# A change to a kernel

A Trainium2 kernel in raw Bass. Each change is traced through the code before it is run; then its result is given, and at the end why.

## The inputs

From the reference program:

~~~python
D_MODEL = 1024
BATCH = 1
SEQ = 1024
DEPTH = 1
DEC_BATCH = 8
DEC_SEQ = 16
PAST_LEN = 1024
CHUNK = 64
D_MIX = D_MODEL
D_ATTN = D_MIX // 2
D_POOL = D_MIX - D_ATTN
HEAD_DIM = 64
N_Q_HEADS = D_ATTN // HEAD_DIM
N_KV_HEADS = 2
Q_PER_KV = N_Q_HEADS // N_KV_HEADS
D_KV = N_KV_HEADS * HEAD_DIM
WINDOW = 128
WIN_CHUNKS = WINDOW // CHUNK
ROPE_THETA = 10000.0
POOL_WINDOWS = (2, 4, 8, 16)
N_POOL_GROUPS = len(POOL_WINDOWS)
POOL_GROUP = D_POOL // N_POOL_GROUPS
POOL_HIST = max(POOL_WINDOWS) - 1
D_IN = D_ATTN + 2 * D_KV + D_ATTN + D_POOL + D_POOL
LN_EPS = 1e-5
DN_ALPHA = (2 * DEPTH) ** 0.25
DN_BETA = (8 * DEPTH) ** -0.25
NEG_INF = -1e30
kernel_name = "hybrid_swa_sink_pool_streaming_step"
_drawn_inputs = setup_inputs
def setup_inputs(seed: int = 0) -> dict:
    key = jax.random.key(seed)
    ks = jax.random.split(key, 16)
    f32 = jnp.float32
    rows = min(WINDOW, PAST_LEN)
    nrm = lambda k, s, sc: jax.random.normal(k, s, f32) * sc
    w_in = nrm(ks[7], (DEPTH, D_MODEL, D_IN), D_MODEL ** -0.5)
    v0 = D_ATTN + D_KV
    w_in = w_in.at[:, :, v0:v0 + D_KV].multiply(DN_BETA)
    return {
        "x_prompt": nrm(ks[0], (BATCH, SEQ, D_MODEL), 1.0),
        "x_sample": nrm(ks[1], (DEC_BATCH, DEC_SEQ, D_MODEL), 1.0),
        "cache_k": nrm(ks[2], (DEPTH, DEC_BATCH, rows, N_KV_HEADS, HEAD_DIM), 1.0),
        "cache_v": nrm(ks[3], (DEPTH, DEC_BATCH, rows, N_KV_HEADS, HEAD_DIM), DN_BETA),
        "state_pool": nrm(ks[4], (DEPTH, DEC_BATCH, POOL_HIST, D_POOL), 1.0),
        "c_prompt": nrm(ks[5], (BATCH, D_MODEL), 1.0),
        "c_sample": nrm(ks[6], (DEC_BATCH, D_MODEL), 1.0),
        "w_ada": nrm(ks[8], (DEPTH, D_MODEL, 3 * D_MODEL), 0.5 * D_MODEL ** -0.5),
        "b_ada": nrm(ks[9], (DEPTH, 3 * D_MODEL), 0.02),
        "w_in": w_in,
        "attn_sinks": nrm(ks[10], (DEPTH, N_Q_HEADS), 0.5),
        "w_pool": nrm(ks[11], (DEPTH, N_POOL_GROUPS, POOL_GROUP, POOL_GROUP), POOL_GROUP ** -0.5),
        "pool_scale": 1.0 + nrm(ks[12], (DEPTH, D_POOL), 0.1),
        "w_out": nrm(ks[13], (DEPTH, D_MIX, D_MODEL), DN_BETA * D_MIX ** -0.5),
        "ln_g": 1.0 + nrm(ks[14], (DEPTH, D_MODEL), 0.05),
        "ln_b": nrm(ks[15], (DEPTH, D_MODEL), 0.02),
    }
def setup_inputs(seed=0):
    import zlib
    import numpy as np
    out = dict(_drawn_inputs(seed))
    spreads = {}
    factors = {'state_pool': 5.01, 'attn_sinks': 8.0, 'pool_scale': 8.0, 'ln_b': 2.869}
    for name, (base, spread) in spreads.items():
        noise = np.random.default_rng([zlib.crc32(name.encode()), seed]).standard_normal(out[name].shape)
        drawn = base * np.exp(spread * noise) if base else spread * noise
        out[name] = __import__('jax').numpy.asarray(drawn.astype(out[name].dtype))
    for name, factor in factors.items():
        out[name] = (out[name] * factor).astype(out[name].dtype)
    return out
~~~

## The kernel

This version passes the check below. Parts that the changes do not touch are left out, as marked.

~~~python
import concourse.bass as bass
from concourse import mybir
import numpy as np
F32 = mybir.dt.float32
F32R = mybir.dt.float32r
ALU = mybir.AluOpType
ACT = mybir.ActivationFunctionType
AX = mybir.AxisListType
P = 128
D = 1024
SEQ = 1024
NSEQ = 8
LS = 16
TOK = SEQ + NSEQ * LS
KT = D // P
TILES = TOK // P
NCH = 3
CW = TOK // NCH
PW2 = SEQ - 2 * CW
HD = 64
QB = 64
NQ = 16
WIN = 128
HIST = 15
NSP = NSEQ // 2
NSTEP = NQ + NSP
ALPHA = float(2.0 ** 0.25)
EPS = 1e-5
SCALE = HD ** -0.5
UE = HIST + SEQ
UW = UE + NSEQ * (HIST + LS)
UB = (UW + 7) // 8 * 8
ADA = [0, 2, 1, 3, 4, 5]
K_BLK, V_BLK = 0, 1
GA_BLK = [2, 3, 4, 5]
Q_BLK = [6, 7, 8, 9]
GROUPS = [3, 2, 1, 0]
U_BLK = [10 + 2 * GROUPS.index(g) for g in range(4)]
GP_BLK = [11 + 2 * GROUPS.index(g) for g in range(4)]
NBLK = 18
RAW = 4
XS = 6
KVS = 4
# ... lines 44 to 63 left out
UNITS = unit_list()
NU = len(UNITS)
BLOCK_OF = {"k": [K_BLK], "v": [V_BLK], "ga": GA_BLK, "q": Q_BLK, "u": U_BLK, "gp": GP_BLK}
def block_of(n):
    kind, j, _ = UNITS[n]
    return BLOCK_OF[kind][j] if kind in BLOCK_OF else None
LAST_UNIT = {block_of(n): n for n in range(NU) if block_of(n) is not None}
FIRST_UNIT = {block_of(n): n for n in reversed(range(NU)) if block_of(n) is not None}
LAST_PROJ = max(LAST_UNIT.values())
FREED_BY_ACT = ("v", "u", "r")
def freed_count(n):
    act = UNITS[n][0] in FREED_BY_ACT
    return act, sum((UNITS[m][0] in FREED_BY_ACT) == act for m in range(n + 1))
def count(kinds, n):
    return sum(UNITS[m][0] in kinds for m in range(n + 1))
def unit_index(kind, j, c):
    return UNITS.index((kind, j, c))
GATES = [n for n in range(NU) if UNITS[n][0] in ("ga", "gp")]
PLACES = [n for n in range(28, LAST_PROJ) if block_of(n) is not None] + [NU - 1] + [NU + m for m in range(1, 2 * TILES)]
SLOTS = {PLACES[4 * s // 3]: [s] for s in range(NSTEP + 2)}
H_ORDER = [(c, g) for pair in ((0, 1), (2, 3)) for c in range(2) for g in pair] + [(2, g) for g in range(4)]
POOL_LOW = [(0, 3), (1, 1), (1, 3), (2, 1), (2, 3)]
ACT_MADE = [(1, 2), (1, 3)]
HX_ORDER = [x for x in H_ORDER if x not in ACT_MADE]
def low_count(c, g):
    return sum((x in POOL_LOW) == ((c, g) in POOL_LOW) for x in H_ORDER[:H_ORDER.index((c, g)) + 1])
def keys_of(i):
    if i >= NQ:
        return WIN, LS
    nk = min(i + 1, 3) * QB
    return min(nk, WIN), max(nk - WIN, 0)
def seconds(i):
    return sum(keys_of(s)[1] > 0 for s in range(i + 1))
def hybrid_step(nc, x_all, cT_d, bT_d, w_ada, w_in, w_out, w_pool, pscale_d, sinkp_d, sinks_d, kcT, vc, kc_tail, vc_tail,
                histT, ln_g, ln_b, ident_d, sel_d, ebc_d, brow_d, cos_d, sin_d,
                y_out, kT_out, vT_out, upT_out, usT_out, kcT_out, vc_out):
    top = [nc.sbuf_base + 31 & ~31]
    def place(name, shape, dt=F32, at=None):
        size = 4
        for s in shape[1:]:
            size *= s
        if at is None:
            at = top[0]
            top[0] = (at + size + 31) & ~31
        return nc.alloc_sbuf_tensor_at(name, shape, dt, offset=at)
    def region(size):
        at = top[0]
        top[0] = (at + size + 31) & ~31
        return at
    r_h = region(2 * KT * TOK * 4)
    h_hi = place("h_hi", [P, KT, TOK], F32R, at=r_h)
# ... lines 115 to 120 left out
    r_q = region(4 * TOK * 4)
    qP = place("qP", [P, NQ, 4, QB], at=r_q)
    qS = place("qS", [P, NSEQ, 4, LS], at=r_q + NQ * 4 * QB * 4)
    xs = place("xs", [P, XS, D], at=r_q)
# ... lines 125 to 127 left out
    Vc = place("Vc", [P, NQ, P])
    r_p = top[0]
    assert r_q + XS * D * 4 <= r_p
    Pb = place("Pb", [P, 2, 4, 192])
    PT1 = place("PT1", [P, 512])
    PT2 = place("PT2", [P, 512])
# ... lines 134 to 165 left out
    ident = place("ident", [P, P])
# ... lines 167 to 196 left out
    proj_ps = nc.alloc_psum_tensor("proj_ps", [P, 3, 512], F32)
    s_ps = nc.alloc_psum_tensor("s_ps", [P, 2, 512], F32)
    t_ps = nc.alloc_psum_tensor("t_ps", [P, 2, 512], F32)
    o_ps = nc.alloc_psum_tensor("o_ps", [P, 512], F32)
    sem = nc.alloc_semaphore
    ld_c = sem("ld_c"); ld_id = sem("ld_id"); ld_small = sem("ld_small"); ld_cs = sem("ld_cs"); ld_brow = sem("ld_brow")
    ld_ada = [[sem(f"ld_ada{i}_{h}") for h in range(2)] for i in range(4)]
    ld_late = sem("ld_late")
    ld_x = [sem(f"ld_x{i}") for i in range(XS)]
    ld_w = [sem(f"ld_w{i}") for i in range(RAW)]
    ld_kv = [sem(f"ld_kv{i}") for i in range(KVS)]
    ld_hist = sem("ld_hist"); ld_ln = sem("ld_ln")
    ld_xf = [sem(f"ld_xf{i}") for i in range(2)]
    st_y = [sem(f"st_y{i}") for i in range(2)]
    st_u = sem("st_u"); st_misc = sem("st_misc"); st_k = sem("st_k"); st_v = sem("st_v")
    ada_done = sem("ada_done"); sel_done = sem("sel_done"); xt_done = sem("xt_done"); unit_done = sem("unit_done")
    vt_done = sem("vt_done"); s_done = sem("s_done"); t_done = sem("t_done"); pv_done = sem("pv_done"); y_done = sem("y_done")
    act_step = sem("act_step"); thc_done = sem("thc_done"); xn_done = sem("xn_done"); ada_evac = sem("ada_evac"); xte_hi = sem("xte_hi")
    hhi_done = sem("hhi_done"); whi_done = sem("whi_done"); act_free = sem("act_free"); th_done = sem("th_done")
    exp_done = sem("exp_done"); es_done = sem("es_done"); pt1_done = sem("pt1_done"); mhi_done = sem("mhi_done"); yn_done = sem("yn_done")
    dve_step = sem("dve_step"); c_done = sem("c_done"); stats_done = sem("stats_done"); xte_lo = sem("xte_lo"); mod_done = sem("mod_done")
    hx_done = sem("hx_done"); hlo_v = sem("hlo_v"); dve_free = sem("dve_free"); rope_done = sem("rope_done"); mg_done = sem("mg_done")
    d_done = sem("d_done"); max_done = sem("max_done"); p_done = sem("p_done"); pt2_done = sem("pt2_done"); mix_done = sem("mix_done")
    vte_done = sem("vte_done"); mlo_v = sem("mlo_v"); mlo_p = sem("mlo_p"); r_done = sem("r_done"); g_done = sem("g_done"); wlo_v = sem("wlo_v"); consts_v = sem("consts_v")
    pool_step = sem("pool_step"); rstd_done = sem("rstd_done"); wlo_done = sem("wlo_done"); hlo_p = sem("hlo_p"); sum_done = sem("sum_done")
    yb_done = sem("yb_done")
    def cols(c):
        return slice(CW * c, CW * (c + 1))
    block = nc.Block()
    with block as block:
        @block.sync
        def _(sp):
            sp.dma_start(cT[:], cT_d).then_inc(ld_c, 16)
            def load_ada(a):
                for h in range(2):
                    k = slice(KT // 2 * h, KT // 2 * (h + 1))
                    sp.dma_start(wada[a][:, k, :], w_ada[ADA[a]][:, k, :]).then_inc(ld_ada[a][h], 16)
            def load_x(t):
                if t >= XS:
                    sp.wait_ge(xt_done, 2 * (t - XS + 1))
                sp.dma_start(xs[:, t % XS, :], x_all[t]).then_inc(ld_x[t % XS], 16)
            def load_w(b):
                if b >= RAW:
                    sp.wait_ge(whi_done, b - RAW + 1)
                    sp.wait_ge(wlo_done, b - RAW + 1)
                sp.dma_start(w_raw[:, b % RAW], w_in[b]).then_inc(ld_w[b % RAW], 16)
            def load_w_out(k):
                b = NBLK + k
                sp.wait_ge(whi_done, b - RAW + 1)
                if k < RAW:
                    sp.wait_ge(wlo_done, b - RAW + 1)
                elif k % 2 == 0:
                    sp.wait_ge(wlo_v, (k - RAW) // 2 + 1)
                else:
                    sp.wait_ge(wlo_done, NBLK + (k - RAW) // 2 + 1)
                sp.dma_start(wo_raw[:, b % RAW], w_out[k]).then_inc(ld_w[b % RAW], 16)
            def load_kv(p):
                pair = slice(2 * p, 2 * p + 2)
                sp.dma_start(Ks[:, p], kcT[pair].rearrange("s p t -> p s t")).then_inc(ld_kv[p], 16)
                sp.dma_start(Vs[:, p], vc[pair].rearrange("s p d -> p s d")).then_inc(ld_kv[p], 16)
            def samples_u():
                return uext[:, UE:UW].rearrange("p (s t) -> p s t", t=HIST + LS)
            def load_history(s):
                if s == 0:
                    sp.wait_ge(rope_done, 15)
                else:
                    sp.wait_ge(d_done, s)
                    sp.wait_ge(st_u, 32 * s)
                sp.dma_start(samples_u()[:, :, 0:HIST], histT[GROUPS[s]]).then_inc(ld_hist, 16)
            def store_u(s):
                g = GROUPS[s]
                sp.wait_ge(act_free, freed_count(unit_index("u", g, NCH - 1))[1])
                sp.dma_start(upT_out[g], uext[:, UE - HIST:UE]).then_inc(st_u, 16)
                sp.dma_start(usT_out[g], samples_u()[:, :, LS:HIST + LS]).then_inc(st_u, 16)
            load_ada(0)
            load_x(0)
            sp.dma_start(ident[:], ident_d).then_inc(ld_id, 16)
            sp.dma_start(sel[:], sel_d).then_inc(ld_id, 16)
            sp.dma_start(bT[:], bT_d).then_inc(ld_id, 16)
# ... lines 276 to 331 left out
            load_w_out(1)
            store_u(2)
            load_w_out(2)
            load_history(3)
            load_w_out(3)
            store_u(3)
            for k in range(RAW, KT):
                load_w_out(k)
            sp.wait_ge(unit_done, LAST_PROJ + 1)
            sp.dma_start(lnG[:], ln_g.to_broadcast([P, D])).then_inc(ld_ln, 16)
            sp.dma_start(lnB[:], ln_b.to_broadcast([P, D])).then_inc(ld_ln, 16)
            sp.wait_ge(whi_done, NBLK + KT)
            sp.wait_ge(wlo_v, KT // 2)
            sp.wait_ge(wlo_done, NBLK + KT // 2)
            for t in range(TILES):
                if t >= 2:
                    sp.wait_ge(r_done, 2 * (t - 1))
                sp.dma_start(xf[:, t % 2, :], x_all[t]).then_inc(ld_xf[t % 2], 16)
                if t >= 1:
                    sp.wait_ge(yb_done, t)
                    sp.dma_start(y_out[t - 1], yr[:, (t - 1) % 2, :]).then_inc(st_y[(t - 1) % 2], 16)
            last = TILES - 1
            for half in range(2):
                w = slice(512 * half, 512 * (half + 1))
                sp.wait_ge(yb_done, TILES + half)
                sp.dma_start(y_out[last][:, w], yr[:, last % 2, w]).then_inc(st_y[last % 2], 16)
            sp.wait_ge(st_y[0], 16 * (TILES // 2 + 2))
            sp.wait_ge(st_y[1], 16 * (TILES // 2))
# ... lines 360 to 362 left out
            sp.wait_ge(st_misc, 16 * 2)
        @block.tensor
        def _(pe):
            def ada(a, slices=range(KT)):
# ... lines 367 to 380 left out
                if slices[-1] == KT - 1:
                    mm.then_inc(ada_done, 1)
            def select(a):
                pe.wait_ge(ada_evac, a + 1)
                if a:
                    pe.wait_ge(mod_done, a)
                for m in range(4):
                    mm = pe.matmul(o_ps[:, 9 * m:9 * m + 9], part[:, a % 2, P * m:P * (m + 1)], sel[:], start=True, stop=True)
                mm.then_inc(sel_done, 1)
            def x_transpose(t):
                pe.wait_ge(xn_done, t + 1)
                if t == 0:
                    pe.wait_ge(ld_id, 48)
                for h in range(2):
                    if t:
                        pe.wait_ge(xte_hi if h else xte_lo, t)
                    for k in range(4):
                        mm = pe.transpose(t_ps[:, h, P * k:P * (k + 1)], xs[:, t % XS, P * (4 * h + k):P * (4 * h + k + 1)], ident[:])
                    mm.then_inc(xt_done, 1)
            def wait_bank(n):
                if n >= 3:
                    act, v = freed_count(n - 3)
                    pe.wait_ge(act_free if act else dve_free, v)
            def unit(n, slices=range(KT)):
# ... lines 405 to 416 left out
                else:
                    b = block_of(n)
                    w = b % 2
                    if n == FIRST_UNIT[b] and slices[0] == 0:
                        pe.wait_ge(whi_done, b + 1)
                        pe.wait_ge(wlo_done, b + 1)
                    if kind == "k":
                        for k in slices:
# ... lines 425 to 438 left out
                if slices[-1] == KT - 1:
                    mm.then_inc(unit_done, 1)
            def v_transposes(m):
                pe.wait_ge(vte_done, m - 1) if m >= 2 else pe.wait_ge(xte_hi if m else xte_lo, TILES)
                if m == 0:
                    pe.wait_ge(act_free, NCH)
                for i in range(4):
# ... lines 446 to 449 left out
                    else:
                        s = 4 * (m - 4) + i
                        mm = pe.transpose(t_ps[0:LS, m % 2, P * i:P * (i + 1)], vT[:, SEQ + LS * s:SEQ + LS * (s + 1)], ident[:])
                mm.then_inc(vt_done, 1)
            def scores(i):
                pe.wait_ge(rope_done, NCH + 3 * NCH + min(QB * i // CW, NCH - 1) + 1)
                if i == 0:
                    pe.wait_ge(ada_evac, 6)
                else:
                    pe.wait_ge(exp_done, i)
                for kv in range(2):
                    r = slice(HD * kv, HD * (kv + 1))
                    if i < NQ:
                        nk = sum(keys_of(i))
                        k0 = QB * (i + 1) - nk
                        for p in range(2):
                            mm = pe.matmul(s_ps[:, kv, 192 * p:192 * p + nk], qP[r, i, 2 * p:2 * p + 2, :],
                                           kT[r, k0:k0 + nk], start=True, stop=True, tile_position=(HD * kv, 0))
                    else:
                        sp_ = i - NQ
                        if kv == 0:
                            pe.wait_ge(ld_kv[sp_], 32)
                        for e in range(2):
                            t0 = SEQ + LS * (2 * sp_ + e)
                            q = qS[r, 2 * sp_ + e, :, :]
                            o = s_ps[HD * e:HD * (e + 1), kv, :]
                            pe.matmul(o[:, 0:WIN], q, Ks[r, sp_, e, :], start=True, stop=True, tile_position=(HD * kv, HD * e))
                            mm = pe.matmul(o[:, WIN:WIN + LS], q, kT[r, t0:t0 + LS], start=True, stop=True, tile_position=(HD * kv, HD * e))
                mm.then_inc(s_done, 1)
            def p_transposes(i):
                pe.wait_ge(p_done, i + 1)
                if i:
                    pe.wait_ge(pt1_done, i)
                    if seconds(i - 1):
                        pe.wait_ge(pt2_done, seconds(i - 1))
                else:
                    pe.wait_ge(vte_done, 6)
                k1, k2 = keys_of(i)
                for j in range(4 if i < NQ else 2):
                    mm = pe.transpose(t_ps[0:k1, 0, P * j:P * (j + 1)], Pb[:, i % 2, j, 0:k1], ident[:])
                    if k2:
                        mm = pe.transpose(t_ps[0:k2, 1, P * j:P * (j + 1)], Pb[:, i % 2, j, WIN:WIN + k2], ident[:])
                mm.then_inc(t_done, 1)
            def values(i):
                pe.wait_ge(pt1_done, i + 1)
                if seconds(i):
                    pe.wait_ge(pt2_done, seconds(i))
                if i:
                    pe.wait_ge(mix_done, i)
                k1, k2 = keys_of(i)
                for kv in range(2):
                    d = slice(HD * kv, HD * (kv + 1))
                    if i < NQ:
                        o = o_ps[d, 0:256]
                        mm = pe.matmul(o, Vc[0:k1, max(i - 2, 0), d], PT1[0:k1, 256 * kv:256 * (kv + 1)], start=True, stop=not k2,
                                       tile_position=(0, HD * kv))
                        if k2:
                            mm = pe.matmul(o, Vc[0:QB, i, d], PT2[0:QB, 256 * kv:256 * (kv + 1)], start=False, stop=True,
                                           tile_position=(0, HD * kv))
                    else:
                        sp_ = i - NQ
                        for e in range(2):
                            o = o_ps[d, HD * e:HD * (e + 1)]
                            w = slice(P * kv + HD * e, P * kv + HD * (e + 1))
                            pe.matmul(o, Vs[:, sp_, e, d], PT1[:, w], start=True, stop=False, tile_position=(0, HD * kv))
                            mm = pe.matmul(o, vnew[0:LS, 2 * sp_ + e, d], PT2[0:LS, w], start=False, stop=True, tile_position=(0, HD * kv))
                mm.then_inc(pv_done, 1)
            def slot(i):
                if 0 <= i - 2 < NSTEP:
                    values(i - 2)
                if 0 <= i - 1 < NSTEP:
                    p_transposes(i - 1)
                if i < NSTEP:
                    scores(i)
            def output_half(t, halves, k):
                for half in halves:
                    o = proj_ps[:, (NU + 2 * t + half) % 3, :]
                    w = slice(512 * half, 512 * (half + 1))
                    pe.matmul(o, m_hi[:, t % 2, k, :], wo_hi[:, k, w], start=(k == 0), stop=False)
                    pe.matmul(o, m_hi[:, t % 2, k, :], wo_lo[:, k, w], start=False, stop=False)
                    mm = pe.matmul(o, m_lo[:, t % 2, k, :], wo_hi[:, k, w], start=False, stop=(k == KT - 1))
                    if k == KT - 1:
                        mm.then_inc(y_done, 1)
            low, high = range(KT // 2), range(KT // 2, KT)
            ada(0)
# ... lines 535 to 561 left out
                for f, a in after.get(n, []):
                    f(a)
                for i in SLOTS.get(n, []):
                    slot(i)
            for t in range(TILES):
                pe.wait_ge(mhi_done, t + 1)
                if t == 0:
                    pe.wait_ge(mlo_v, 1)
                    wait_bank(NU)
                    wait_bank(NU + 1)
                    for k in range(KT):
                        pe.wait_ge(whi_done, NBLK + k + 1)
                        pe.wait_ge(wlo_v if k % 2 == 0 else wlo_done, (0 if k % 2 == 0 else NBLK) + k // 2 + 1)
                        output_half(0, (0, 1), k)
                    for i in SLOTS.get(NU, []) + SLOTS.get(NU + 1, []):
                        slot(i)
                    continue
                pe.wait_ge(mlo_p, t)
                for half in range(2):
                    m = 2 * t + half
                    if m < 3:
                        wait_bank(NU + m)
                    else:
                        pe.wait_ge(g_done, m - 2)
                    for k in range(KT):
                        output_half(t, (half,), k)
                    for i in SLOTS.get(NU + m, []):
                        slot(i)
        @block.scalar
        def _(act):
            def normalise(t):
                act.wait_ge(rstd_done, t + 1)
                act.activation(xs[:, t % XS, :], xs[:, t % XS, :], ACT.Identity, bias=nmr[:, t:t + 1], scale=rstd[:, t:t + 1]).then_inc(xn_done, 1)
            def evac_ada(a):
                act.wait_ge(ada_done, a + 1)
                if a >= 2:
                    act.wait_ge(sel_done, min(a - 1, 4))
                act.activation(part[:, a % 2, :], s_ps[:, a % 2, :], ACT.Identity, scale=0.5).then_inc(ada_evac, 1)
            def evac_xt(t):
                if t >= 6:
                    act.wait_ge(xt_done, 2 * t + 1)
                    act.activation(xnT[:, 0:4, P * t:P * (t + 1)], t_ps[:, 0, :].rearrange("p (k t) -> p k t", t=P), ACT.Copy).then_inc(xte_lo, 1)
                act.wait_ge(xt_done, 2 * t + 2)
                act.activation(xnT[:, 4:8, P * t:P * (t + 1)], t_ps[:, 1, :].rearrange("p (k t) -> p k t", t=P), ACT.Copy).then_inc(xte_hi, 1)
            def h_high(c, groups=range(4)):
                for g in groups:
                    if (c, g) in HX_ORDER:
                        act.wait_ge(hx_done, HX_ORDER.index((c, g)) + 1)
                    act.activation(h_hi[:, 2 * g:2 * g + 2, cols(c)], xnT[:, 2 * g:2 * g + 2, cols(c)], ACT.Copy).then_inc(hhi_done, 1)
            def h_ops():
                act.wait_ge(mod_done, 4)
                act.wait_ge(xte_lo, 6)
                act.wait_ge(xte_hi, 6)
                for k in range(KT // 2, KT):
                    x = xnT[:, k, cols(1)]
                    act.activation(x, x, ACT.Identity, bias=shT[:, k, 0:1], scale=s1T[:, k, 0:1]).then_inc(act_step, 1)
                act.wait_ge(act_step, 4)
            def w_high(b):
                act.wait_ge(ld_w[b % RAW], 16 * (b // RAW + 1))
                if b >= 2:
                    act.wait_ge(unit_done, LAST_UNIT[b - 2] + 1)
                act.activation(w_hi[:, b % 2], w_raw[:, b % RAW], ACT.Copy).then_inc(whi_done, 1)
            def evac_unit(n):
                kind, j, c = UNITS[n]
# ... lines 626 to 655 left out
            def slot(i):
                if 0 <= i - 1 < NSTEP:
                    k1, _ = keys_of(i - 1)
                    w = 512 if i - 1 < NQ else 256
                    act.wait_ge(t_done, i)
                    if i >= 2:
                        act.wait_ge(pv_done, i - 1)
                    act.activation(PT1[0:k1, 0:w], t_ps[0:k1, 0, 0:w], ACT.Copy).then_inc(pt1_done, 1)
                if i < NSTEP:
                    act.wait_ge(max_done, i + 1)
                    if i == 0:
                        act.wait_ge(st_v, 16)
                    if i >= 2:
                        act.wait_ge(t_done, i - 1)
                        act.wait_ge(p_done, i - 1)
                    nj, nk = (4 if i < NQ else 2), sum(keys_of(i))
                    act.activation(es[:, i % 2, 0:nj], sdl[:, i % 2, 0:nj], ACT.Exp).then_inc(es_done, 1)
                    for j in range(nj):
                        src = s_ps[:, j // 2, 192 * (j % 2):192 * (j % 2) + nk] if i < NQ else s_ps[:, j, 0:nk]
                        e = act.activation(Pb[:, i % 2, j, 0:nk], src, ACT.Exp, bias=negm[:, i % 2, j:j + 1], scale=SCALE,
                                           accum_out=rs[:, i % 2, j:j + 1])
                    e.then_inc(exp_done, 1)
            def wo_high(k):
                i = NBLK + k
                act.wait_ge(ld_w[i % RAW], 16 * (i // RAW + 1))
                act.activation(wo_hi[:, k, :], wo_raw[:, i % RAW, :], ACT.Copy).then_inc(whi_done, 1)
            def mixed_high(t):
                act.wait_ge(mix_done, 2 * t + 2 if t < TILES - 1 else NSTEP)
                act.wait_ge(dve_free, freed_count(unit_index("z", GROUPS[3], t // 3))[1])
                if t >= 2:
                    act.wait_ge(y_done, 2 * (t - 1))
                act.activation(m_hi[:, t % 2], mixed[:, :, P * t:P * (t + 1)], ACT.Copy).then_inc(mhi_done, 1)
            act.wait_ge(ld_c, 16)
# ... lines 689 to 750 left out
        def _(dve):
            steps = [0]
            def link(ins):
                steps[0] += 1
                ins.then_inc(dve_step, 1)
                dve.wait_ge(dve_step, steps[0])
            def stats(t, src):
                b = t % 2
                dve.bn_stats(bnst[:, b, 0:6], src[:, 0:512])
                link(dve.bn_stats(bnst[:, b, 6:12], src[:, 512:1024]))
                mean_var(t)
            def mean_var(t):
                b = t % 2
                link(dve.bn_aggr(mv[:, b, :], bnst[:, b, :]))
                dve.tensor_scalar(nmu[:, t:t + 1], mv[:, b, 0:1], -1.0, None, ALU.mult)
                dve.tensor_scalar(veps[:, t:t + 1], mv[:, b, 1:2], EPS, None, ALU.add).then_inc(stats_done, 1)
            def x_stats(t):
                dve.wait_ge(ld_x[t % XS], 16 * (t // XS + 1))
                stats(t, xs[:, t % XS, :])
            def evac_xt(t):
                dve.wait_ge(xt_done, 2 * t + 1)
                dve.tensor_copy(xnT[:, 0:4, P * t:P * (t + 1)], t_ps[:, 0, :].rearrange("p (k t) -> p k t", t=P)).then_inc(xte_lo, 1)
            def modulation(a):
                dve.wait_ge(sel_done, a + 1)
                if a == 0:
                    dve.wait_ge(ld_id, 48)
                ci = ADA[a]
                dst = shT if ci < 2 else s1T
                k0 = 4 * (ci % 2)
                dve.scalar_tensor_tensor(dst[:, k0:k0 + 4, :], o_ps[:, 0:36].rearrange("p (k s) -> p k s", s=9), 0.0 if ci < 2 else 1.0,
                                         bT[:, 4 * ci:4 * ci + 4].unsqueeze(2).to_broadcast([P, 4, 9]), ALU.add, ALU.add).then_inc(mod_done, 1)
            def h_ops(c, groups=range(4)):
# ... lines 783 to 787 left out
                for g in groups:
# ... lines 789 to 791 left out
                    if c < 2:
                        last.then_inc(hx_done, 1)
                if c == 2:
                    link(last)
            def h_samples():
                dve.wait_ge(xte_hi, TILES)
                dve.wait_ge(xte_lo, TILES)
                for k0 in (0, KT // 2):
                    ks = slice(k0, k0 + KT // 2)
                    v = xnT[:, ks, SEQ:TOK].rearrange("p k (s t) -> p k s t", t=LS)
                    link(dve.tensor_tensor(v, v, s1T[:, ks, 1:9].unsqueeze(3).to_broadcast([P, KT // 2, NSEQ, LS]), ALU.mult))
                    dve.tensor_tensor(v, v, shT[:, ks, 1:9].unsqueeze(3).to_broadcast([P, KT // 2, NSEQ, LS]), ALU.add).then_inc(hx_done, 2)
            def h_low(c, groups):
                for g in groups:
                    dve.wait_ge(hhi_done, H_ORDER.index((c, g)) + 1)
                    w = slice(2 * g, 2 * g + 2)
                    dve.tensor_tensor(h_lo[:, w, cols(c)], xnT[:, w, cols(c)], h_hi[:, w, cols(c)].bitcast(F32), ALU.subtract).then_inc(hlo_v, 1)
            def evac_unit(n):
# ... lines 810 to 813 left out
                if kind in ("k", "q"):
# ... lines 815 to 821 left out
                    dve.stream_shuffle(rt1[:, r, :], src, [(m + 16) % 32 for m in range(32)])
                    dve.tensor_tensor(rt2[:, r, :], src, cosT[:, cols(c)], ALU.mult).then_inc(dve_free, 1)
                    dve.wait_ge(dve_free, freed_count(n)[1])
                    link(dve.tensor_tensor(rt1[:, r, :], rt1[:, r, :], sinT[:, cols(c)], ALU.mult))
# ... lines 826 to 832 left out
                    if c == 2:
                        a, b = (x[:, r, pw:CW].rearrange("p (s t) -> p s t", t=LS) for x in (rt1, rt2))
                        last = dve.tensor_tensor(qS[:, :, j, :], a, b, ALU.add)
                    last.then_inc(rope_done, 1)
                elif kind in ("ga", "gp"):
                    i = count(("ga", "gp"), n) - 1
                    dve.wait_ge(th_done, i + 1)
                    if n == FIRST_UNIT[GA_BLK[0]]:
                        dve.wait_ge(hlo_p, len(POOL_LOW))
                        dve.wait_ge(hhi_done, 12)
                    dst = mixed[:, j if kind == "ga" else 4 + j, cols(c)]
                    dve.scalar_tensor_tensor(dst, th[:, i % 2, :], 1.0, src, ALU.add, ALU.mult).then_inc(dve_free, 1)
                else:
                    dve.wait_ge(unit_done, n + 1)
                    dve.wait_ge(dve_free, freed_count(unit_index("gp", j, c))[1])
                    dst = mixed[:, 4 + j, cols(c)]
                    dve.scalar_tensor_tensor(dst, src, psc2[:, j:j + 1], dst, ALU.mult, ALU.mult).then_inc(dve_free, 1)
            def pool_mean(g):
                w = 2 << g
                s, d = (sA, sB) if g % 2 == 0 else (sB, sA)
                dve.wait_ge(sum_done, GROUPS.index(g) + 1)
                link(dve.tensor_tensor(fix[:, 0:w - 1], s[:, HIST:HIST + w - 1], invc[:, 0:w - 1], ALU.mult))
                dve.scalar_tensor_tensor(d[:, w - 1:SEQ], s[:, HIST + w - 1:UE], 1.0 / w, uext[:, HIST + w - 1:UE], ALU.mult, ALU.subtract)
                dve.tensor_tensor(d[:, 0:w - 1], fix[:, 0:w - 1], uext[:, HIST:HIST + w - 1], ALU.subtract)
                def samples(x):
                    return x[:, UE:UW].rearrange("p (s t) -> p s t", t=HIST + LS)[:, :, HIST:]
                dve.scalar_tensor_tensor(d[:, SEQ:TOK].rearrange("p (s t) -> p s t", t=LS), samples(s), 1.0 / w, samples(uext),
                                         ALU.mult, ALU.subtract).then_inc(d_done, 1)
            def evac_v(m):
                dve.wait_ge(vt_done, m + 1)
                if m < 4:
                    if m < 3:
                        dve.tensor_copy(Vc[:, 4 * m:4 * m + 4, :], t_ps[:, m % 2, :].rearrange("p (c d) -> p c d", d=P)).then_inc(vte_done, 1)
                    else:
                        dve.tensor_copy(Vc[:, 12:15, :], t_ps[:, 1, 0:3 * P].rearrange("p (c d) -> p c d", d=P))
                        dve.tensor_copy(Vc[0:QB, 15, :], t_ps[0:QB, 1, 3 * P:4 * P]).then_inc(vte_done, 1)
                else:
                    dve.tensor_copy(vnew[:, 4 * (m - 4):4 * (m - 3), :], t_ps[0:LS, m % 2, :].rearrange("p (c d) -> p c d", d=P)).then_inc(vte_done, 1)
            def mix(i):
                dve.wait_ge(pv_done, i + 1)
                if i < NQ:
                    g = mixed[:, 0:4, QB * i:QB * (i + 1)]
                    dve.scalar_tensor_tensor(g, o_ps[:, 0:256].rearrange("p (j t) -> p j t", t=QB), 0.5, g, ALU.mult, ALU.mult).then_inc(mix_done, 1)
                else:
                    for e in range(2):
                        t0 = SEQ + LS * (2 * (i - NQ) + e)
                        g = mixed[:, 0:4, t0:t0 + LS]
                        last = dve.scalar_tensor_tensor(g, o_ps[:, HD * e:HD * (e + 1)].rearrange("p (j t) -> p j t", t=LS), 0.5, g, ALU.mult, ALU.mult)
                    last.then_inc(mix_done, 1)
            def slot(i):
                if 0 <= i - 2 < NSTEP:
                    mix(i - 2)
                if 0 <= i - 1 < NSTEP and keys_of(i - 1)[1]:
                    k2 = keys_of(i - 1)[1]
                    w = 512 if i - 1 < NQ else 256
                    dve.wait_ge(t_done, i)
                    if i >= 2:
                        dve.wait_ge(pv_done, i - 1)
                    dve.tensor_copy(PT2[0:k2, 0:w], t_ps[0:k2, 1, 0:w]).then_inc(pt2_done, 1)
                if i < NSTEP:
                    b, nk = i % 2, sum(keys_of(i))
                    dve.wait_ge(s_done, i + 1)
                    if i < NQ:
                        nj, sink = 4, nsp
                        src = s_ps[:, :, 0:384].rearrange("p b (r n) -> p b r n", n=192)[:, :, :, 0:nk]
                        out = mxs[:, b, :].rearrange("p (b r) -> p b r", r=2)
                    else:
                        nj, sink = 2, nss
                        src, out = s_ps[:, :, 0:nk], mxs[:, b, 0:2]
                    link(dve.tensor_reduce(out, src, AX.X, ALU.max))
                    link(dve.scalar_tensor_tensor(negm[:, b, 0:nj], mxs[:, b, 0:nj], -SCALE, sink[:, 0:nj], ALU.mult, ALU.min))
                    dve.tensor_tensor(sdl[:, b, 0:nj], negm[:, b, 0:nj], sink[:, 0:nj], ALU.subtract).then_inc(max_done, 1)
                    dve.wait_ge(exp_done, i + 1)
                    dve.wait_ge(es_done, i + 1)
                    link(dve.tensor_tensor(den[:, b, 0:nj], rs[:, b, 0:nj], es[:, b, 0:nj], ALU.add))
                    link(dve.reciprocal(rden[:, b, 0:nj], den[:, b, 0:nj]))
                    p = Pb[:, b, 0:nj, 0:nk]
                    dve.tensor_tensor(p, p, rden[:, b, 0:nj].unsqueeze(2).to_broadcast([P, nj, nk]), ALU.mult).then_inc(p_done, 1)
            def wo_low(k):
                dve.wait_ge(whi_done, NBLK + k + 1)
                dve.tensor_tensor(wo_lo[:, k, :], wo_raw[:, (NBLK + k) % RAW, :], wo_hi[:, k, :].bitcast(F32), ALU.subtract).then_inc(wlo_v, 1)
            link(dve.memset(cpad[:], 0.0))
            dve.memset(mhalf[:], -0.5).then_inc(consts_v, 1)
            dve.wait_ge(thc_done, 1)
            dve.scalar_tensor_tensor(cpad[:, :, 0:9], thc[:], 1.0, cT[:], ALU.add, ALU.mult).then_inc(c_done, 1)
            for m in range(HIST):
                last = dve.memset(invc[:, m:m + 1], 1.0 / (m + 1))
# ... lines 920 to 953 left out
            for n in range(6, NU):
                if n == 9:
                    dve.wait_ge(ld_small, 16 * 5)
                    dve.tensor_scalar(psc2[:], psc[:], 0.5, None, ALU.mult)
                    dve.tensor_scalar(nsp[:], skp[:], -1.0, None, ALU.mult)
                    link(dve.tensor_scalar(nss[:], sks[:], -1.0, None, ALU.mult))
                kind, j, c = UNITS[n]
                evac_unit(n)
                if kind == "gp" and c == (NCH - 1 if j != GROUPS[3] else 0):
                    pool_mean(j)
                for m in after.get(n, []):
                    evac_v(m)
                if UNITS[n] == ("z", GROUPS[3], 1):
                    dve.wait_ge(mhi_done, 1)
                    dve.tensor_tensor(m_lo[:, 0], mixed[:, :, 0:P], m_hi[:, 0].bitcast(F32), ALU.subtract).then_inc(mlo_v, 1)
                if n == NU - 1:
                    wo_low(0)
                    wo_low(2)
                for i in SLOTS.get(n, []):
                    slot(i)
            for k in range(4, KT, 2):
                wo_low(k)
            for t in range(TILES):
                row = 0 if t < TILES - 1 else 1
                for half in range(2):
                    m = 2 * t + half
                    w = slice(512 * half, 512 * (half + 1))
                    r = yr[:, t % 2, w]
                    dve.wait_ge(y_done, m + 1)
                    if m == 0:
                        dve.wait_ge(act_free, freed_count(unit_index("r", 1, 1))[1])
                        dve.wait_ge(whi_done, NBLK + KT)
                        dve.wait_ge(wlo_done, NBLK + KT // 2)
                    if t >= 2 and half == 0:
                        dve.wait_ge(st_y[t % 2], 16 * (t // 2))
                    dve.tensor_tensor(r, proj_ps[:, (NU + m) % 3, :], gateB[:, row, w], ALU.mult).then_inc(g_done, 1)
                    dve.wait_ge(g_done, m + 1)
                    dve.wait_ge(ld_xf[t % 2], 16 * (t // 2 + 1))
                    dve.scalar_tensor_tensor(r, xf[:, t % 2, w], ALPHA, r, ALU.mult, ALU.add).then_inc(r_done, 1)
                    dve.wait_ge(r_done, m + 1)
                    last = dve.bn_stats(bnst[:, (TILES + t) % 2, 6 * half:6 * half + 6], r)
                    if half:
                        link(last)
                        mean_var(TILES + t)
                        dve.wait_ge(stats_done, TILES + t + 1)
                        if t == 0:
                            dve.wait_ge(ld_ln, 32)
                        r = yr[:, t % 2, :]
                        link(dve.scalar_tensor_tensor(r, r, nmu[:, TILES + t:TILES + t + 1], lnG[:], ALU.add, ALU.mult))
                        dve.wait_ge(rstd_done, TILES + t + 1)
                        for w in [slice(0, D)] if t < TILES - 1 else [slice(0, 512), slice(512, D)]:
                            dve.scalar_tensor_tensor(r[:, w], r[:, w], rstd[:, TILES + t:TILES + t + 1], lnB[:, w], ALU.mult, ALU.add).then_inc(yb_done, 1)
                    for i in SLOTS.get(NU + m, []):
                        slot(i)
        @block.gpsimd
        def _(pool):
            steps = [0]
            def link(ins):
                steps[0] += 1
                ins.then_inc(pool_step, 1)
                pool.wait_ge(pool_step, steps[0])
            def inv_std(t):
                pool.wait_ge(stats_done, t + 1)
                power = pool.tensor_tensor(rstd[:, t:t + 1], veps[:, t:t + 1], mhalf[:], ALU.pow)
                if t < TILES:
                    link(power)
                    power = pool.tensor_tensor(nmr[:, t:t + 1], nmu[:, t:t + 1], rstd[:, t:t + 1], ALU.mult)
                power.then_inc(rstd_done, 1)
            def w_low(b):
                pool.wait_ge(whi_done, b + 1)
                pool.tensor_tensor(w_lo[:, b % 2], w_raw[:, b % RAW], w_hi[:, b % 2].bitcast(F32), ALU.subtract).then_inc(wlo_done, 1)
            def h_low(c, groups=(1, 3)):
                for g in groups:
                    pool.wait_ge(hhi_done, H_ORDER.index((c, g)) + 1)
                    w = slice(2 * g, 2 * g + 2)
                    pool.tensor_tensor(h_lo[:, w, cols(c)], xnT[:, w, cols(c)], h_hi[:, w, cols(c)].bitcast(F32), ALU.subtract).then_inc(hlo_p, 1)
            def window_sums(s, part):
                g = GROUPS[s]
                if s == 0 and part == 0:
                    pool.wait_ge(rope_done, 15)
                    link(pool.memset(uext[:, 0:HIST], 0.0))
                pool.wait_ge(act_free, freed_count(unit_index("u", g, 1 + part))[1])
                if part:
                    pool.wait_ge(ld_hist, 16 * (s + 1))
                elif s:
                    pool.wait_ge(unit_done, unit_index("z", GROUPS[s - 1], NCH - 1) + 1)
                src, lag = uext, 1
                for m in range(g + 1):
                    dst = sA if m % 2 == 0 else sB
                    end = HIST + 2 * CW - (lag - 1)
                    a, b = (end, UW) if part else (2 * lag - 1, end)
                    ins = pool.tensor_tensor(dst[:, a:b], src[:, a:b], src[:, a - lag:b - lag], ALU.add)
                    if m < g or not part:
                        link(ins)
                    src, lag = dst, 2 * lag
                if part:
                    ins.then_inc(sum_done, 1)
# ... lines 1051 to 1063 left out
            inv_std(8)
            h_low(1, (3,))
            h_low(2)
            for b in range(2, NBLK):
                s = (b - 12) // 2 if b < NBLK - 1 else 3
                if b >= 12 and (b % 2 == 0):
                    window_sums(s, 0)
                w_low(b)
                if b >= 12 and (b % 2 == 0):
                    window_sums(s, 1)
            window_sums(3, 0)
            window_sums(3, 1)
            for k in range(1, KT, 2):
                pool.wait_ge(whi_done, NBLK + k + 1)
                pool.tensor_tensor(wo_lo[:, k, :], wo_raw[:, (NBLK + k) % RAW, :], wo_hi[:, k, :].bitcast(F32), ALU.subtract).then_inc(wlo_done, 1)
            for t in range(TILES):
                if t + 1 < TILES:
                    pool.wait_ge(mhi_done, t + 2)
                    pool.tensor_tensor(m_lo[:, (t + 1) % 2], mixed[:, :, P * (t + 1):P * (t + 2)], m_hi[:, (t + 1) % 2].bitcast(F32),
                                       ALU.subtract).then_inc(mlo_p, 1)
                inv_std(TILES + t)
def head_dims():
    return np.concatenate([np.r_[16 * q:16 * q + 16, 32 + 16 * q:32 + 16 * q + 16] for q in range(2)])
def projection_columns():
    perm = head_dims()
    pair = [np.r_[HD * j:HD * (j + 1), HD * (4 + j):HD * (5 + j)] for j in range(4)]
    qpair = [np.r_[HD * j + perm, HD * (4 + j) + perm] for j in range(4)]
    k = 512 + np.r_[perm, HD + perm]
    v = 640 + np.arange(P)
    ga = [768 + p for p in pair]
    pooled = [a for g in GROUPS for a in (1280 + P * g + np.arange(P), 1792 + P * g + np.arange(P))]
    return np.concatenate([k, v, *ga, *qpair, *pooled])
def tables():
    pos = np.concatenate([np.arange(SEQ), np.tile(1024 + np.arange(LS), NSEQ)]).astype(np.float32)
    half = HD // 2
    inv = (10000.0 ** (-np.arange(half) / half)).astype(np.float32)
    ang = (inv[:, None] * pos[None, :]).astype(np.float64)
    perm = head_dims()
    rows = np.r_[perm, perm]
    cos = np.cos(ang).astype(np.float32)[rows % half]
    sin = np.sin(ang).astype(np.float32)[rows % half] * np.where(rows < half, -1.0, 1.0).astype(np.float32)[:, None]
    ident = np.eye(P, dtype=np.float32)
# ... lines 1106 to 1115 left out
def kernel(x_prompt, x_sample, cache_k, cache_v, state_pool, c_prompt, c_sample, w_ada, b_ada, w_in, attn_sinks, w_pool,
# ... lines 1117 to 1119 left out
    A = np.asarray
    cos, sin, ident, sel, ebc = tables()
# ... lines 1122 to 1127 left out
    arrays = {
# ... lines 1129 to 1137 left out
        "sinks_d": np.tile(np.repeat(sinks.reshape(2, 4).T, LS, axis=0), (2, 1)),
# ... lines 1139 to 1155 left out
    args = {n: nc.dram_tensor(n, a.shape, mybir.dt.from_np(a.dtype), kind="ExternalInput").ap() for n, a in arrays.items()}
    args.update({n: nc.dram_tensor(n, s, F32, kind="ExternalOutput").ap() for n, s in outs.items()})
# ... lines 1158 to 1163 left out
    def sample_cache(old, new):
        return np.concatenate([old.reshape(NSEQ, WIN - LS, 2, HD), new[WIN:].reshape(NSEQ, LS, 2, HD)], 1)[None]
# ... lines 1166 to 1170 left out
~~~

## The check

Each version is built for the chip and then run in the instruction-level simulator with its race detector on. The run must end, and the outputs must be finite and agree with the reference within bounds. A version can fail by a data race, a semaphore race, a deadlock, NaN or inf, wrong values, a read of memory that it has not written, or a refusal by the build. The simulator fills memory that was never written with NaN and refuses most reads of bytes that still belong to an earlier tile.

## Change 1, to the kernel above

~~~diff
--- before.py
+++ after.py
@@ -92,6 +92,12 @@
         return WIN, LS
     nk = min(i + 1, 3) * QB
     return min(nk, WIN), max(nk - WIN, 0)
+def packed(i):
+    return 3 <= i < NQ
+POOL_WO = (3,)
+def wo_low_count(k):
+    same = sum((x in POOL_WO) == (k in POOL_WO) for x in range(k + 1))
+    return NBLK + same if k in POOL_WO else same
 def seconds(i):
     return sum(keys_of(s)[1] > 0 for s in range(i + 1))
 def hybrid_step(nc, x_all, cT_d, bT_d, w_ada, w_in, w_out, w_pool, pscale_d, sinkp_d, sinks_d, kcT, vc, kc_tail, vc_tail,
@@ -210,7 +216,7 @@
     st_y = [sem(f"st_y{i}") for i in range(2)]
     st_u = sem("st_u"); st_misc = sem("st_misc"); st_k = sem("st_k"); st_v = sem("st_v")
     ada_done = sem("ada_done"); sel_done = sem("sel_done"); xt_done = sem("xt_done"); unit_done = sem("unit_done")
-    vt_done = sem("vt_done"); s_done = sem("s_done"); t_done = sem("t_done"); pv_done = sem("pv_done"); y_done = sem("y_done")
+    vt_done = sem("vt_done"); s_done = sem("s_done"); t_done = sem("t_done"); pv_done = sem("pv_done"); pv_low = sem("pv_low"); y_done = sem("y_done")
     act_step = sem("act_step"); thc_done = sem("thc_done"); xn_done = sem("xn_done"); ada_evac = sem("ada_evac"); xte_hi = sem("xte_hi")
     hhi_done = sem("hhi_done"); whi_done = sem("whi_done"); act_free = sem("act_free"); th_done = sem("th_done")
     exp_done = sem("exp_done"); es_done = sem("es_done"); pt1_done = sem("pt1_done"); mhi_done = sem("mhi_done"); yn_done = sem("yn_done")
@@ -245,10 +251,8 @@
                 sp.wait_ge(whi_done, b - RAW + 1)
                 if k < RAW:
                     sp.wait_ge(wlo_done, b - RAW + 1)
-                elif k % 2 == 0:
-                    sp.wait_ge(wlo_v, (k - RAW) // 2 + 1)
                 else:
-                    sp.wait_ge(wlo_done, NBLK + (k - RAW) // 2 + 1)
+                    sp.wait_ge(wlo_done if k - RAW in POOL_WO else wlo_v, wo_low_count(k - RAW))
                 sp.dma_start(wo_raw[:, b % RAW], w_out[k]).then_inc(ld_w[b % RAW], 16)
             def load_kv(p):
                 pair = slice(2 * p, 2 * p + 2)
@@ -341,8 +345,8 @@
             sp.dma_start(lnG[:], ln_g.to_broadcast([P, D])).then_inc(ld_ln, 16)
             sp.dma_start(lnB[:], ln_b.to_broadcast([P, D])).then_inc(ld_ln, 16)
             sp.wait_ge(whi_done, NBLK + KT)
-            sp.wait_ge(wlo_v, KT // 2)
-            sp.wait_ge(wlo_done, NBLK + KT // 2)
+            sp.wait_ge(wlo_v, KT - len(POOL_WO))
+            sp.wait_ge(wlo_done, NBLK + len(POOL_WO))
             for t in range(TILES):
                 if t >= 2:
                     sp.wait_ge(r_done, 2 * (t - 1))
@@ -485,6 +489,12 @@
                 else:
                     pe.wait_ge(vte_done, 6)
                 k1, k2 = keys_of(i)
+                if packed(i):
+                    rows = Pb[:, i % 2].rearrange("p j n -> p (j n)")
+                    for m in range(6):
+                        mm = pe.transpose(t_ps[:, m // 4, P * (m % 4):P * (m % 4 + 1)], rows[:, P * m:P * (m + 1)], ident[:])
+                    mm.then_inc(t_done, 1)
+                    return
                 for j in range(4 if i < NQ else 2):
                     mm = pe.transpose(t_ps[0:k1, 0, P * j:P * (j + 1)], Pb[:, i % 2, j, 0:k1], ident[:])
                     if k2:
@@ -497,6 +507,21 @@
                 if i:
                     pe.wait_ge(mix_done, i)
                 k1, k2 = keys_of(i)
+                if packed(i):
+                    block = [(PT1 if m < 4 else PT2)[:, P * (m % 4):P * (m % 4 + 1)] for m in range(6)]
+                    heads = [(slice(HD * kv, HD * (kv + 1)), HD * kv) for kv in range(2)]
+                    for kv, (d, col) in enumerate(heads):
+                        pe.matmul(o_ps[d, 0:P], Vc[:, i - 2, d], block[3 * kv], start=True, stop=False, tile_position=(0, col))
+                        pe.matmul(o_ps[d, 0:P], Vc[0:QB, i, d], block[3 * kv + 1][0:QB], start=False, stop=True,
+                                  tile_position=(0, col)).then_inc(pv_low, 1)
+                    for kv, (d, col) in enumerate(heads):
+                        pe.matmul(o_ps[d, P:2 * P], Vc[:, i - 1, d], block[3 * kv + 2], start=True, stop=False, tile_position=(0, col))
+                    pe.wait_ge(pv_low, 2 * sum(packed(s) for s in range(i + 1)))
+                    for kv, (d, col) in enumerate(heads):
+                        mm = pe.matmul(o_ps[d, P:2 * P], Vc[QB:P, i - 3, d], block[3 * kv + 1][QB:P], start=False, stop=True,
+                                       tile_position=(QB, col))
+                    mm.then_inc(pv_done, 1)
+                    return
                 for kv in range(2):
                     d = slice(HD * kv, HD * (kv + 1))
                     if i < NQ:
@@ -571,7 +596,7 @@
                     wait_bank(NU + 1)
                     for k in range(KT):
                         pe.wait_ge(whi_done, NBLK + k + 1)
-                        pe.wait_ge(wlo_v if k % 2 == 0 else wlo_done, (0 if k % 2 == 0 else NBLK) + k // 2 + 1)
+                        pe.wait_ge(wlo_done if k in POOL_WO else wlo_v, wo_low_count(k))
                         output_half(0, (0, 1), k)
                     for i in SLOTS.get(NU, []) + SLOTS.get(NU + 1, []):
                         slot(i)
@@ -885,6 +910,8 @@
                 if 0 <= i - 1 < NSTEP and keys_of(i - 1)[1]:
                     k2 = keys_of(i - 1)[1]
                     w = 512 if i - 1 < NQ else 256
+                    if packed(i - 1):
+                        k2, w = P, 256
                     dve.wait_ge(t_done, i)
                     if i >= 2:
                         dve.wait_ge(pv_done, i - 1)
@@ -967,11 +994,11 @@
                     dve.wait_ge(mhi_done, 1)
                     dve.tensor_tensor(m_lo[:, 0], mixed[:, :, 0:P], m_hi[:, 0].bitcast(F32), ALU.subtract).then_inc(mlo_v, 1)
                 if n == NU - 1:
-                    wo_low(0)
-                    wo_low(2)
+                    for k in range(3):
+                        wo_low(k)
                 for i in SLOTS.get(n, []):
                     slot(i)
-            for k in range(4, KT, 2):
+            for k in range(4, KT):
                 wo_low(k)
             for t in range(TILES):
                 row = 0 if t < TILES - 1 else 1
@@ -983,7 +1010,7 @@
                     if m == 0:
                         dve.wait_ge(act_free, freed_count(unit_index("r", 1, 1))[1])
                         dve.wait_ge(whi_done, NBLK + KT)
-                        dve.wait_ge(wlo_done, NBLK + KT // 2)
+                        dve.wait_ge(wlo_done, NBLK + len(POOL_WO))
                     if t >= 2 and half == 0:
                         dve.wait_ge(st_y[t % 2], 16 * (t // 2))
                     dve.tensor_tensor(r, proj_ps[:, (NU + m) % 3, :], gateB[:, row, w], ALU.mult).then_inc(g_done, 1)
@@ -1073,7 +1100,7 @@
                     window_sums(s, 1)
             window_sums(3, 0)
             window_sums(3, 1)
-            for k in range(1, KT, 2):
+            for k in POOL_WO:
                 pool.wait_ge(whi_done, NBLK + k + 1)
                 pool.tensor_tensor(wo_lo[:, k, :], wo_raw[:, (NBLK + k) % RAW, :], wo_hi[:, k, :].bitcast(F32), ALU.subtract).then_inc(wlo_done, 1)
             for t in range(TILES):
~~~

### Trace

1. The hunks, in order.
   - Helpers: `packed(i)` is true for i = 3..15. `POOL_WO = (3,)`. `wo_low_count(k)` gives a semaphore target.
   - A new semaphore `pv_low`.
   - sync `load_w_out`: the waits for k = 4..7 on `wlo_v`/`wlo_done`, guarding the `wo_raw` slots.
   - sync: the totals before the `xf` loads become `wlo_v` 7 and `wlo_done` 19.
   - PE `p_transposes`: for packed steps, six 128x128 transposes of `Pb` into `t_ps` banks 0 and 1.
   - PE `values`: for packed steps, eight matmuls into `o_ps` from `PT1`, `PT2`, `Vc`, with a wait on `pv_low`.
   - PE output, t = 0: the wait per k.
   - DVE slot: the `PT2` copy becomes [128, 256].
   - DVE: `wo_low` for k = 0, 1, 2 and then 4..7; the `wlo_done` total changes.
   - Pool: only k = 3 of `wo_lo`.

2. `wo_low_count` by hand. k = 0, 1, 2 give 1, 2, 3. k = 3 gives 18 + 1 = 19. k = 4, 5, 6, 7 give 4, 5, 6, 7. DVE increments `wlo_v` in the order 0, 1, 2, 4, 5, 6, 7, so each target is exactly the increment of its own k. Pool increments `wlo_done` 18 times in `w_low` and once for k = 3, which is 19. The totals `KT - len(POOL_WO)` = 7 and `NBLK + len(POOL_WO)` = 19 agree. `mlo_v` is a separate semaphore.

3. Are the `wo_raw` slots reused safely? `load_w_out(4)`, (5), (6), (7) overwrite what k = 0, 1, 2, 3 read, since b % 4 repeats after four. The waits are `wlo_v` 1, 2, 3 and `wlo_done` 19, plus `whi_done` b - 3 for the ACT reader. Both readers are covered in each case.

4. Does the move of k = 1, 5, 7 to DVE make a cycle? At n = NU - 1, DVE runs 0, 1, 2. The old code already ran `wo_low(2)` there, which waits `whi_done` 21. k = 1 needs 20, so nothing later is asked for. After the loop, `wo_low(7)` needs `whi_done` 26. That needs load 7, which needs `wlo_done` 19 from Pool, which needs `whi_done` 22 and load 3. Loads 4, 5, 6 need only the three DVE results made at NU - 1.
   The old DVE went from `wo_low(6)` straight to `dve.wait_ge(y_done, m + 1)`, and PE gives that only after waiting `whi_done` for k = 7. So 26 could already be reached without DVE work past that point. The ACT order of `wo_high` is left out, but this dependence does not rest on it. No cycle follows.

5. Does a later writer overtake a moved read? `yr` and `xf` are written after the weights. DVE writes `yr` after `y_done`, and PE waited `wlo_v` 7 and `wlo_done` 19 before that. The sync queue waits on both totals as well. Pool now reaches its `m_lo` loop earlier, but each trip that writes `m_lo` still begins with `pool.wait_ge(mhi_done, t + 2)`, and for t + 1 >= 2 `mixed_high` waits `y_done` first. The placement of `m_lo` and `wo_lo` is in left-out lines, so aliasing there cannot be checked. For the new DVE writes, the last z evacuation has already waited for `unit_done` = NU, hence for every projection.

6. The layout of the packed transposes. `Pb` is [P, 2, 4, 192]; one buffer flattens to 768 = 6 x 128 columns. For i = 3..15, `nk` = 192, so ACT writes every column of all four j, DVE scales them, and `p_done` is waited on. No unwritten column is read.
   Block 0 is j0 keys 0..127. Block 1 holds j0 keys 128..191 in rows 0..63 and j1 keys 0..63 in rows 64..127. Block 2 is j1 keys 64..191. Blocks 3..5 repeat this for j2 and j3. Blocks 0..3 fill bank 0 (512 columns) and 4, 5 fill columns 0..255 of bank 1.

7. The copies. ACT copies `PT1[0:128, 0:512]` from bank 0. DVE, with `k2, w = P, 256`, copies all 128 rows of blocks 4 and 5. `values` maps m < 4 to `PT1` and m = 4, 5 to `PT2[:, 0:128]` and `[:, 128:256]`, the same places.
   Reuse: DVE waits `t_done` and `pv_done` before overwriting `PT2`, and PE waits `pt1_done` and `pt2_done` of the previous step before new transposes. `seconds` counts from i = 2 on, unchanged. At i = 2 the old form still applies, and at i = 16 the sample form returns with `PT2[0:16, 0:256]`. Each step reads only what its own copy wrote.

8. Do the value rows match the key rows? The old form shows that `Vc[:, c]` holds keys from 64c, 128 of them. Step i starts at key 64(i - 2).
   - j0: block 0 with `Vc[:, i - 2]`, then rows 0..63 of block 1 with `Vc[0:QB, i]`, keys 64i on: right.
   - j1: block 2 starts at key 64(i - 1), with `Vc[:, i - 1]`: right. Rows 64..127 of block 1 are keys 64(i - 2) on; `Vc[QB:P, i - 3]` starts at 64(i - 3) + 64: the same.
   
   First trip i = 3: chunks 1, 3, 2, 0. Middle i = 9: 7, 9, 8, 6. Last i = 15: 13, 15 (rows 0..63 only, all that `evac_v` writes), 14, 12. Every chunk and row exists, and `vte_done` 6 was waited on at step 0.
   Output columns: j = 2kv goes to `o_ps[d, 0:128]` and j = 2kv + 1 to 128..255, as in the old 256-wide product.

9. Do the accumulation flags survive two groups in one bank? The PSUM page of the Trainium skill says a first matmul clears the written bits, not the data, for the whole bank in the quadrants it writes. For kv = 0 the group on columns 0..127 is finished before `start=True` on columns 128..255 clears its bits, so its data stays. The kv = 1 groups lie in quadrants 2 and 3, so the two second groups open together do not touch one another's bits. The final matmuls add where the bits are set.

10. Can row tiles collide in `o_ps`? The same page warns that two TensorE writes from different row tiles of one tiling mode into one bank and quadrant raise a collision. The products on rows 0..63 sit at (0, col), the late ones at (64, col), and these could overlap in the array. Each row-0 product increments `pv_low`, and `pe.wait_ge(pv_low, 2 * sum(...))` demands 2 at i = 3, 14 at i = 9, 26 at i = 15: every increment so far, so no partial count can pass.
    The K = 128 products are not covered by that wait. Into the same quadrants, however, they use the same array rows 64..127 and columns as the late product, so they are not disjoint tiles, and the TensorE page states that matmuls start and complete in program order. The pair that could run side by side, K = 128 of kv = 1 and the late product of kv = 0, writes different quadrants.

11. Are the late operands legal, and who reads next? `Vc[QB:P]` and `block[...][QB:P]` both start at partition 64, matching row 64; the outputs start at 0 or 64, matching `col`. `pv_done` rides on the last matmul, and in-order completion covers the kv = 0 one. `mix` waits for it, and the next `values` waits `mix_done`. The local name `block` inside `values` does not touch the outer one. One more semaphore keeps the total near 100.

12. Weighing: no printed line gives a fault. The riskiest new access is the row-64 product into `o_ps[d, P:2 * P]`, closed by the `pv_low` wait together with matmul order. What remains open is the hidden placement and a stricter row-tile check in the simulator. The forecast is that the version passes.

Verdict before the run: it passes the check (chance of passing: 81 in 100).

### Result

The version passed the check.

## Why change 1 passed

A near version failed with a data race:

~~~text
PsumBankConflict: PSUM bank conflict (core 0): DVE READ(t_ps) and the earlier PE WRITE(t_ps) both use PSUM bank 6, partitions 0-31, and nothing orders them: the earlier instruction is PE instruction #1064 and engine DVE is only synchronized with PE instructions through #1058.
Prior Instruction I-1550 :  PE Matmult out=[dt.float32@t_ps_set+640:[[1024, 128], [1, 128]]] in=[dt.float32@ident_93_set:[[128, 128], [1, 128]], dt.float32@Pb_64_set+640:[[1536, 128], [1, 128]]] start_tensor_calc=True stop_tensor_calc=True is_transpose=True tile_size=(128, 128) tile_position=(0, 0)  update:S[t_done]++1
[cut]
~~~

From that version to this one (the hunks that bear on the fault; one other is left out):

~~~diff
--- before.py
+++ after.py
@@ -508,14 +508,22 @@
                     pe.wait_ge(mix_done, i)
                 k1, k2 = keys_of(i)
+                if packed(i):
+                    block = [(PT1 if m < 4 else PT2)[:, P * (m % 4):P * (m % 4 + 1)] for m in range(6)]
+                    heads = [(slice(HD * kv, HD * (kv + 1)), HD * kv) for kv in range(2)]
+                    for kv, (d, col) in enumerate(heads):
+                        pe.matmul(o_ps[d, 0:P], Vc[:, i - 2, d], block[3 * kv], start=True, stop=False, tile_position=(0, col))
+                        pe.matmul(o_ps[d, 0:P], Vc[0:QB, i, d], block[3 * kv + 1][0:QB], start=False, stop=True,
+                                  tile_position=(0, col)).then_inc(pv_low, 1)
+                    for kv, (d, col) in enumerate(heads):
+                        pe.matmul(o_ps[d, P:2 * P], Vc[:, i - 1, d], block[3 * kv + 2], start=True, stop=False, tile_position=(0, col))
+                    pe.wait_ge(pv_low, 2 * sum(packed(s) for s in range(i + 1)))
+                    for kv, (d, col) in enumerate(heads):
+                        mm = pe.matmul(o_ps[d, P:2 * P], Vc[QB:P, i - 3, d], block[3 * kv + 1][QB:P], start=False, stop=True,
+                                       tile_position=(QB, col))
+                    mm.then_inc(pv_done, 1)
+                    return
                 for kv in range(2):
                     d = slice(HD * kv, HD * (kv + 1))
-                    if packed(i):
-                        blocks = [(PT1 if m < 4 else PT2)[:, P * (m % 4):P * (m % 4 + 1)] for m in range(3 * kv, 3 * kv + 3)]
-                        first, second = o_ps[d, 0:P], t_ps[d, 1, 2 * P:3 * P]
-                        pe.matmul(first, Vc[:, i - 2, d], blocks[0], start=True, stop=False, tile_position=(0, HD * kv))
-                        pe.matmul(first, Vc[0:QB, i, d], blocks[1][0:QB], start=False, stop=True, tile_position=(0, HD * kv))
-                        pe.matmul(second, Vc[:, i - 1, d], blocks[2], start=True, stop=False, tile_position=(0, HD * kv))
-                        mm = pe.matmul(second, Vc[QB:P, i - 3, d], blocks[1][QB:P], start=False, stop=True, tile_position=(QB, HD * kv))
-                    elif i < NQ:
+                    if i < NQ:
                         o = o_ps[d, 0:256]
                         mm = pe.matmul(o, Vc[0:k1, max(i - 2, 0), d], PT1[0:k1, 256 * kv:256 * (kv + 1)], start=True, stop=not k2,
@@ -890,9 +898,4 @@
                 if i < NQ:
                     g = mixed[:, 0:4, QB * i:QB * (i + 1)]
-                    if packed(i):
-                        for o, h in ((o_ps[:, 0:P], g[:, 0:2]), (t_ps[:, 1, 2 * P:3 * P], g[:, 2:4])):
-                            last = dve.scalar_tensor_tensor(h, o.rearrange("p (j t) -> p j t", t=QB), 0.5, h, ALU.mult, ALU.mult)
-                        last.then_inc(mix_done, 1)
-                        return
                     dve.scalar_tensor_tensor(g, o_ps[:, 0:256].rearrange("p (j t) -> p j t", t=QB), 0.5, g, ALU.mult, ALU.mult).then_inc(mix_done, 1)
                 else:
~~~

The easiest place to break was where the second half of each packed product lands. Here all four products per head pair go to `o_ps`. `mix` reads only `o_ps[:, 0:256]` after `pv_done`, and the next `values` waits `pe.wait_ge(mix_done, i)`.

The near version put that half in `t_ps[d, 1, 2 * P:3 * P]`. In `slot`, PE issues `p_transposes(i - 1)` right after `values(i - 2)`. That function waits `p_done`, `pt1_done` and `pt2_done`, never `mix_done`, so DVE's `mix(i - 2)` could read the bank while new transposes wrote it.

The message's write, `t_ps_set+640` from `Pb_64_set+640`, is block 5 (512 + 128; 5 x 128) of an even step, with `t_done` on it. The reader is cut off, but the code leaves only `mix`: the `PT2` copy waits `t_done`, while the message has DVE synchronized only through #1058, before all six transposes of that step (#1059 to #1064). The rule is in the message: one bank, same partitions, nothing orders them. The PSUM page agrees, by bank and quadrant.

In this version DVE's packed-step reads of `t_ps` are only the `PT2` copies, held by `t_done` before and `pt2_done` after.

Sharing `o_ps` brings row tiles 0 and 64 into one bank. `pe.wait_ge(pv_low, ...)` orders the 64-row products of row tile 0 before those of row tile 64; no run that shares `o_ps` this way without the wait is shown.

The trace in hindsight. The forecast was right. Steps 7 and 11 close the near version's conflict (`t_done`/`pt2_done`, `pv_done`/`mix_done`); step 10 closes the row tiles, its counts 2, 14, 26 correct.

Step 4's "Loads 4, 5, 6 need only the three DVE results" leaves out that `load_w_out` also waits `whi_done` 19, 20, 21. `wo_low(0)`, `wo_low(1)` and `wo_low(2)` wait for the same counts, so these waits add nothing and its conclusion stands.

Step 5's "the last z evacuation has already waited for `unit_done` = NU" rests on the left-out `unit_list`. Step 8's key rows rest on the old form, with `v_transposes` partly hidden.

The pass settles, for the simulator, the hidden placement and the row-tile check left open in step 12. It settles nothing about the chip.

To carry over. When a matmul result moves to another PSUM bank, check that the next PE writer of that whole bank waits for the result's reader, not just the writer of the same columns; when row tiles of one tiling mode come to share a bank and quadrant, check that a completion wait or an explicit drain stands between them.
